# A change to a kernel

A Trainium2 kernel in Tile. Each change is traced through the code before it is run; then its result is given, and at the end why.

## The inputs

From the reference program:

~~~python
D_MODEL = 1024
BATCH = 1
SEQ = 256
DEPTH = 2
GROUP_WIDTH = D_MODEL // 4
N_GROUPS = 5
MIX_WIDTH = N_GROUPS * GROUP_WIDTH
POOL_WINDOWS = (2, 4, 8, 16)
POOL_CH = GROUP_WIDTH // len(POOL_WINDOWS)
CONV_WIDTH = 31
SHORT_CONV_WIDTH = 3
DIFF_HEADS = 4
DIFF_HEAD_DIM = GROUP_WIDTH // (2 * DIFF_HEADS)
MEM_HEADS = 4
MEM_HEAD_DIM = GROUP_WIDTH // MEM_HEADS
N_MEM = 256
Q_BLOCK = 128
PEER_HEADS = 8
PEER_N_KEYS = 128
PEER_N_EXPERTS = PEER_N_KEYS * PEER_N_KEYS
PEER_TOPK = 16
PEER_QUERY_DIM = 256
PEER_HALF = PEER_QUERY_DIM // 2
PEER_CHUNK = 128
EPS = 1e-6
IN_COLS = 10 * GROUP_WIDTH
IN_SPLITS = (GROUP_WIDTH, 3 * GROUP_WIDTH, 6 * GROUP_WIDTH, 9 * GROUP_WIDTH)
CHUNK = 64
N_MIXERS = 2
CONV_WIDTH_2 = 4
D_RNN = D_MODEL
LRU_BLOCKS = 8
LRU_BLOCK_W = D_RNN // LRU_BLOCKS
RG_C = 8.0
GDN_HEAD_DIM = 128
GDN_HEADS = max(4, D_MODEL // GDN_HEAD_DIM)
GDN_DK = GDN_HEAD_DIM
GDN_DV = GDN_HEAD_DIM
GDN_HK = GDN_HEADS * GDN_DK
GDN_HV = GDN_HEADS * GDN_DV
def setup_inputs(seed=0):
    out = dict(first_inputs(seed))
    for name, value in second_inputs(seed + 1).items():
        if name != "x":
            out[name + "_2"] = value
    return out
def setup_inputs(seed=0):
    import zlib
    import numpy as np
    out = dict(_drawn_inputs(seed))
    spreads = {}
    factors = {'conv_ln_g': 4.605,
     'conv_ln_b': 5.542,
     'diff_qk_norm': 3.674,
     'diff_subln': 5.76,
     'mem_norm': 3.932,
     'mem_qk_norm': 4.085,
     'norm_ffn': 7.346,
     'ada_b_2': 2.859,
     'norm_g_2': 7.913,
     'final_g_2': 8.646,
     'lru_conv_b_2': 8.0,
     'lru_gate_b_2': 24.492,
     'gdn_onorm_g_2': 32.459}
    for name, (base, spread) in spreads.items():
        noise = np.random.default_rng([zlib.crc32(name.encode()), seed]).standard_normal(out[name].shape)
        drawn = base * np.exp(spread * noise) if base else spread * noise
        out[name] = jnp.asarray(drawn.astype(out[name].dtype))
    for name, factor in factors.items():
        out[name] = (out[name] * factor).astype(out[name].dtype)
    return out
~~~

## The kernel

This version passes the check below. Parts that the changes do not touch are left out, as marked.

~~~python
import math
from collections import deque
from contextlib import ExitStack, contextmanager
import numpy as np
import concourse.bass as bass
import concourse.tile as tile
from concourse import mybir
F32 = mybir.dt.float32
F32R = mybir.dt.float32r
BF = mybir.dt.bfloat16
I32 = mybir.dt.int32
U32 = mybir.dt.uint32
AF = mybir.ActivationFunctionType
OP = mybir.AluOpType
AX = mybir.AxisListType
PSUM = bass.MemoryType.PSUM
L = 2
T = 256
# ... lines 19 to 45 left out
def pack(inp):
    cols = np.empty((128, NCOLS), np.float32)
    for (k, l), (o, w) in COLS.items():
        a = np.asarray(inp[k])
        a = a[l] if k not in ("c_2",) else a[0]
        if k in ("conv_dw", "sconv_w", "lru_conv_w_2", "gdn_conv_w_2"):
            taps = a.shape[0]
            a = a.reshape(taps, -1, 128).transpose(2, 1, 0)
        elif k in ("diff_qk_norm", "mem_qk_norm"):
            a = np.tile(a, (1, 128 // a.shape[1])).T
# ... lines 56 to 64 left out
def consts():
# ... lines 66 to 74 left out
    alibi = np.stack([-np.float32(2.0 ** (-2.0 * (h + 1))) * dist for h in range(4)], 1).astype(np.float32)
    return pool, alibi
class K:
# ... lines 78 to 86 left out
        self.seq, self.raws, self.tiles = [], deque(), deque()
# ... lines 88 to 101 left out
    def setup(self):
# ... lines 103 to 105 left out
        row = self.ring.tile([128, D], F32, name="raw", bufs=RAW)
# ... lines 107 to 120 left out
        for n in range(2):
            self.mm(self.g0[n], self.triu[0:1, :], row[0:1, n * 512:(n + 1) * 512])
# ... lines 123 to 141 left out
                self.tc.tile_pool(name="sm", bufs=2) as self.sm:
# ... lines 143 to 153 left out
    def row(self, k, l=0):
# ... lines 155 to 174 left out
    def spawn(self, g):
        self.bg.append(g)
    def pump(self, n=1):
        for _ in range(n):
# ... lines 179 to 186 left out
    def fill(self):
        self.credit = min(self.credit + self.rate, 2 * self.rate)
        for lane in (self.bg, self.slow):
            for _ in range(len(lane)):
                if self.credit <= 0:
                    return
                g = lane.popleft()
# ... lines 194 to 199 left out
    def drain(self):
        while self.slow:
            self.fill()
        while self.bg:
            self.pump()
    def together(self, gens):
        q = deque(gens)
        while q:
# ... lines 208 to 215 left out
    def step(lane):
        while lane:
            try:
                next(lane[0])
                return
            except StopIteration:
                lane.popleft()
    def ps(self, dt=F32):
        return self.pp.tile([128, 512], dt, name="ps")
    def mm(self, out, lhsT, rhs, start=True, stop=True, skip=False):
        self.nc.tensor.matmul(out, lhsT, rhs, start=start, stop=stop, skip_group_check=skip)
    def mm3(self, out, a, b, start, stop, skip=False):
        self.mm(out, a[0], b[0], start, False, skip)
        self.mm(out, a[0], b[1], False, False, skip)
        self.mm(out, a[1], b[0], False, stop, skip)
    def tr(self, out, in_):
        self.nc.tensor.transpose(out, in_, self.ident)
    def evac(self, out, in_, scale=None, eng=None):
# ... lines 234 to 236 left out
        if eng == "act":
            if scale is None:
                self.nc.scalar.activation(out, in_, AF.Copy)
            else:
                self.nc.scalar.activation(out, in_, AF.Copy, scale=scale)
        elif scale is None:
            self.nc.vector.tensor_copy(out, in_)
        else:
            self.nc.vector.tensor_scalar(out, in_, scale, None, op0=OP.mult)
    def split(self, x, h, l, low="vector", later=None, dve=False):
        if dve:
            self.nc.vector.tensor_copy(h, x)
        else:
            self.nc.scalar.activation(h, x, AF.Copy)
# ... lines 251 to 258 left out
    def advance(self, ahead=2, later=None, dve=False):
        n = len(self.seq)
        later = self.later if later is None else later
        while self.parted < min(n, self.used + ahead):
# ... lines 263 to 270 left out
    def load(self, upto):
        while self.loaded < upto:
# ... lines 273 to 279 left out
    def clear(self, l):
# ... lines 281 to 284 left out
        src = zero[:, None, :].to_broadcast([128, 4, 256])
# ... lines 286 to 313 left out
    def gemm_T(self, xT, arr, i):
        v = self.ps().rearrange("p (j t) -> p j t", j=2)
        for j in range(2):
# ... lines 317 to 321 left out
            for n, (k, x) in enumerate(pairs):
                self.mm(v[:, j, :], w[0][:, k, :], x[:, k, :], k == 0 and x is xT[0], False)
                if n % 4 == 3:
                    self.tick()
            for k in range(8):
                self.mm(v[:, j, :], w[1][:, k, :], xT[0][:, k, :], False, k == 7)
# ... lines 328 to 330 left out
    def gemm_tok(self, xT, arr, i):
        v = self.ps().rearrange("p (c n) -> p c n", c=2)
        for kh in range(2):
            w = [t.rearrange("p (k n) -> p k n", n=256) for t in self.weight(arr, i + kh)]
            for p, x in ((0, xT[0]), (0, xT[1]), (1, xT[0])):
                for c in range(2):
                    for k in range(4):
                        self.mm(v[:, c, :], x[:, 4 * kh + k, c * 128:(c + 1) * 128], w[p][:, k, :],
# ... lines 339 to 341 left out
    def wide(self, zT, order, arr, slots=None):
        acc = [[self.ps() for n in range(2)] for c in range(2)]
        last = len(order) - 1
        def mm(o, c, n, w, p, z):
            for k in range(2):
                b = order[o] if slots is None else slots[order[o]]
                self.mm(acc[c][n], z[:, 2 * b + k, c * 128:(c + 1) * 128],
                        w[p].rearrange("p (k n) -> p k n", n=512)[:, k, :],
                        o + k + p == 0 and z is zT[0], o == last and k == 1 and p == 1)
        def wait(o):
            while self.ready is not None and order[o] not in self.ready:
                self.tick()
        three = ((0, zT[0]), (0, zT[1]), (1, zT[0]))
        for o in range(last):
            wait(o)
            for n in range(2):
                w = self.weight(arr, 2 * o + n)
                for p, z in three:
                    for c in range(2):
                        mm(o, c, n, w, p, z)
# ... lines 362 to 364 left out
        def tail():
            for c in range(2):
                for n in range(2):
                    for p, z in three:
                        mm(last, c, n, w[n], p, z)
# ... lines 370 to 375 left out
    def absorb(self, c, n):
        acc, gate = self.acc
        s = slice(n * 512, (n + 1) * 512)
# ... lines 379 to 385 left out
    def enter(self, xs, g, out, shift=None, between=None):
        nc = self.nc
        ss = [self.tp.tile([128, 5], F32, name="abq") for c in range(2)]
        half = [slice(n * 512, (n + 1) * 512) for n in range(2)]
# ... lines 390 to 392 left out
        def square(c, n):
            q = ss[c]
            nc.scalar.activation(junk, self.x[:, c, half[n]], AF.Square, accum_out=q[:, n:n + 1])
            if shift is not None:
                nc.gpsimd.tensor_mul(xs[:, c, half[n]], self.x[:, c, half[n]], g[:, half[n]])
            if n:
                nc.scalar.activation(q[:, 3:4], q[:, 1:2], AF.Sqrt, bias=q[:, 2:3], scale=1.0 / D)
        def bias(c):
            nc.vector.tensor_scalar(ss[c][:, 2:3], ss[c][:, 0:1], 1.0 / D, EPS, op0=OP.mult, op1=OP.add)
        def scale(c, ns=(0, 1)):
            rs = ss[c][:, 4:5]
            if 0 in ns:
                nc.vector.reciprocal(rs, ss[c][:, 3:4])
# ... lines 406 to 419 left out
        def chain():
# ... lines 421 to 424 left out
            bias(0)
# ... lines 426 to 429 left out
            scale(0, [0])
            yield
            add(1, 1)
            bias(1)
            square(1, 1)
            scale(0, [1])
# ... lines 436 to 440 left out
            while calls[0] < 7:
                yield
            scale(1)
# ... lines 444 to 446 left out
        with self.ordered("DVE", "Activation", "PE", "Pool"):
            if between is None:
                for _ in chain():
# ... lines 450 to 453 left out
                for _ in t1:
# ... lines 455 to 458 left out
            else:
# ... lines 460 to 474 left out
                while todo or low:
# ... lines 476 to 479 left out
    def rsqrt(self, ss, n, shape, name, pool=None):
        pool = pool or self.sm
        sd = pool.tile(shape, F32, name=name + "s")
        self.nc.scalar.activation(sd, ss, AF.Sqrt, bias=self.eps, scale=1.0 / n)
        rs = pool.tile(shape, F32, name=name + "r")
        self.nc.vector.reciprocal(rs, sd)
        return rs
    def rsq(self, ss, n, shape, name, pool=None):
        v = self.nc.vector
        m, y, t = [(pool or self.sm).tile(shape, F32, name=name + k) for k in "myt"]
# ... lines 490 to 503 left out
    def rms(self, x, n, name, junk):
        ss = self.sm.tile([128, 2], F32, name=name + "q")
        self.nc.scalar.activation(junk[:, 0, :n], x[:, 0, :], AF.Square, accum_out=ss[:, 0:1])
        self.nc.vector.scalar_tensor_tensor(junk[:, 1, :n], x[:, 1, :], 1.0, x[:, 1, :], op0=OP.mult, op1=OP.mult,
                                            accum_out=ss[:, 1:2])
# ... lines 509 to 511 left out
    def turn(self, xs, c, out, later=None, src=None):
        cs = slice(c * 128, (c + 1) * 128)
        for k4 in range(0, 8, 4):
            ps = self.ps()
            for k in range(4):
                self.tr(ps[:, k * 128:(k + 1) * 128], xs[:, c if src is None else src, (k4 + k) * 128:(k4 + k + 1) * 128])
            self.split(ps.rearrange("p (k t) -> p k t", k=4), out[0][:, k4:k4 + 4, cs], out[1][:, k4:k4 + 4, cs],
                       later=later)
            yield
    def bank(self):
        while self.live >= self.limit:
# ... lines 523 to 530 stand in the diff
        return t
    def headnorm(self, y, nh, hd, col, out, name):
        nc = self.nc
        n = 2 * nh
        v = y.rearrange("p c (h d) -> p (c h) d", d=hd)
        sq = self.wk.tile([128, n, hd], F32, name="sq" + name, bufs=1)
        nc.scalar.activation(sq, v, AF.Square)
        yield
        yield
        ss = self.sm.tile([128, n], F32, name="hs" + name)
        nc.vector.tensor_reduce(ss, sq, axis=AX.X, op=OP.add)
        yield 0.6
        rs = yield from self.rsq(ss, hd, [128, n], "hr" + name)
        nc.vector.tensor_mul(v, v, rs[:, :, None].to_broadcast([128, n, hd]))
        yield 0.6
        for _ in range(HWAIT[self.layer]):
            yield
        pt = yield from self.bank()
        for j in range(2):
            for c in range(2):
                self.tr(pt[:, j * T + c * 128:j * T + (c + 1) * 128], y[:, c, j * 128:(j + 1) * 128])
        yield
        nc.scalar.activation(out.rearrange("p j t -> p (j t)"), pt, AF.Copy, scale=col)
        self.free()
# ... lines 555 to 558 left out
    def slot(self, g):
        while ZSLOT[g] and not self.mdone:
            yield
        return 2 * ZSLOT[g]
    def mem_prep(self, l):
# ... lines 564 to 573 left out
        for c in range(2):
# ... lines 575 to 577 left out
            for _ in range(MWAIT):
                yield
            ss = self.tp.tile([128, 3], F32, name="abq")
            for n in range(2):
                junk = self.ps()
                nc.scalar.activation(junk, m[:, n * 512:(n + 1) * 512], AF.Square, accum_out=ss[:, n:n + 1])
# ... lines 584 to 592 left out
    def into_z(self, l, g, ps):
# ... lines 594 to 596 left out
        for j in range(2):
            self.nc.scalar.activation(zh[:, j, :], ps[:, j, :], AF.Copy, scale=gc[:, j:j + 1])
        yield
        for j in range(2):
            self.nc.vector.scalar_tensor_tensor(zl[:, j, :], ps[:, j, :], gc[:, j:j + 1], zh[:, j, :],
                                                op0=OP.mult, op1=OP.subtract)
        self.ready.add(g)
        yield 0.8
    def finish_tok(self, l, g, y):
        ss = self.sm.tile([128, 2], F32, name=f"ftq{g}")
        junk = self.wk.tile([128, 2, 256], F32, name=f"fsq{g}", bufs=1)
        for c in range(2):
            self.nc.scalar.activation(junk[:, c, :], y[:, c, :], AF.Square, accum_out=ss[:, c:c + 1])
# ... lines 610 to 614 left out
        ps = yield from self.bank()
        p = ps.rearrange("p (j t) -> p j t", j=2)
        for j in range(2):
            for c in range(2):
                self.tr(p[:, j, c * 128:(c + 1) * 128], y[:, c, j * 128:(j + 1) * 128])
        yield
        yield from self.into_z(l, g, p)
        self.free()
    def spread_rms(self, sq, name):
        ps = yield from self.bank()
        for c in range(2):
            for j in range(2):
                self.mm(ps[:, c:c + 1], sq[:, j, c * 128:(c + 1) * 128], self.ones, j == 0, j == 1)
        yield
        rs = yield from self.rsq(ps[:, 0:2], 256, [128, 2], name)
        self.free()
        bc = yield from self.bank()
        for c in range(2):
            self.mm(bc[:, c * 128:(c + 1) * 128], rs[:, c:c + 1].to_broadcast([128, 128]), self.ident)
        yield
        return bc
    def finish_T(self, l, g, y):
# ... lines 637 to 646 left out
        self.free()
# ... lines 648 to 652 left out
    def conv_mixer(self, l, gate, a, pw):
        nc = self.nc
        nc.scalar.activation(gate, gate, AF.Tanh, scale=0.5)
# ... lines 656 to 676 left out
        mu = yield from self.bank()
        for j in range(2):
            self.mm(mu[:, :T], mean, h[:, j, :], j == 0, j == 1)
        yield
        yield
        nc.vector.tensor_sub(h, h, mu[:, None, :T].to_broadcast([128, 2, T]))
        self.free()
# ... lines 684 to 694 left out
        nc.vector.tensor_mul(h, h, bc[:, None, :T].to_broadcast([128, 2, T]))
        self.free()
        yield 0.8
        for j in range(2):
            nc.scalar.activation(gate[:, j, :], h[:, j, :], AF.Tanh, bias=lgb[:, 2 + j:3 + j], scale=lgb[:, j:j + 1])
# ... lines 700 to 705 left out
        y = yield from self.bank()
        for j in range(2):
            for k in range(2):
                self.mm(y[:, j * T:(j + 1) * T], pw[:, k, j * 128:(j + 1) * 128], h[:, k, :], k == 0, k == 1)
# ... lines 710 to 712 left out
        self.free()
# ... lines 714 to 735 left out
    def pool_mixer(self, l, u, bd, poolm):
        yield
        pd = self.wk.tile([128, 2, T], F32, name="pd", bufs=1)
        ps = yield from self.bank()
        for j in range(2):
            for g in range(2):
                for c in range(2):
                    self.mm(ps[g * 64:(g + 1) * 64, j * T:(j + 1) * T], u[:, c, (2 * j + g) * 64:(2 * j + g + 1) * 64],
# ... lines 744 to 750 left out
        for j in range(2):
            self.mm(ps[:, j * T:(j + 1) * T], bd[:, j, :], pd[:, j, :])
# ... lines 753 to 756 left out
        self.free()
        yield
        yield from self.finish_T(l, 0, u)
    def lam(self, l):
        nc = self.nc
        lp = self.rowload("diff_lambda", l).rearrange("p (a b d) -> p a b d", a=2, b=2)
        pr = self.sm.tile([128, 2, 32], F32, name="lpr")
        self.tc.keep_in_program_order(nc.vector.tensor_mul(pr, lp[:, :, 0, :], lp[:, :, 1, :]))
        s = self.sm.tile([128, 2], F32, name="lps")
        nc.vector.tensor_reduce(s, pr, axis=AX.X, op=OP.add)
        e = self.sm.tile([128, 2], F32, name="lpe")
        self.tc.keep_in_program_order(nc.scalar.activation(e, s, AF.Exp))
        o = self.xp.tile([128, 1], F32, name="lam")
# ... lines 770 to 825 stand in the diff
            yield
        sq = self.wk.tile([128, 2, 256], F32, name="fsq2", bufs=1)
        o = V["o"]
        nc.scalar.activation(sq, o, AF.Square)
        yield
        yield
        ss = self.sm.tile([128, 8], F32, name="dss")
        nc.vector.tensor_reduce(ss, sq.rearrange("p c (h d) -> p (c h) d", d=64), axis=AX.X, op=OP.add)
        yield 0.6
        rs = yield from self.rsq(ss, 64, [128, 8], "dsr")
        nc.vector.tensor_scalar(rs, rs, 1.0 - (0.8 - 0.6 * math.exp(-0.3 * l)), None, op0=OP.mult)
        ov = o.rearrange("p c (h d) -> p (c h) d", d=64)
        nc.vector.tensor_mul(ov, ov, rs[:, :, None].to_broadcast([128, 8, 64]))
        yield 0.6
        nc.vector.tensor_mul(ov, ov, V["sub"][:, None, :].to_broadcast([128, 8, 64]))
        yield 0.6
        yield from self.finish_tok(l, 2, o)
    def mem_lane(self, units, lane, V):
        nc = self.nc
# ... lines 845 to 867 stand in the diff
            yield
        r = self.sm.tile([128, 8], F32, name="mr")
        nc.vector.reciprocal(r, V["sum"])
        yv = V["o"].rearrange("p c (h d) -> p (c h) d", d=64)
        nc.vector.tensor_mul(yv, yv, r[:, :, None].to_broadcast([128, 8, 64]))
        yield 0.7
        yield from self.finish_tok(l, 4, V["o"])
    def normed(self, V, key, y, nh, hd, col, name):
        out = self.wk.tile([128, 2, T], F32, name="T" + name, bufs=1)
        yield from self.headnorm(y, nh, hd, col, out, name)
        V[key] = out
# ... lines 879 to 884 left out
    def mixing(self, l):
# ... lines 886 to 889 left out
        self.limit, self.live, self.ready = BANKS, 0, set()
        xs = self.xp.tile([128, 2, D], F32, name="xs")
        xT = self.parts("xT")
        alibi = self.xp.tile([128, 2, 4, T], F32, name="alibi")
# ... lines 894 to 896 left out
        M, V = {"n": 0}, {"n": 0, "alibi": alibi}
        mk = []
        def keys():
            while not self.mready:
                self.tick()
            mk.append(self.kept(self.gemm_tok(self.mT, f"w_mem_kv{l}", 0), "mk"))
        def memory():
            self.spawn(self.normed(M, "k", mk[0], *mn, mq[:, 1:2], "mk"))
            M["v"] = self.kept(self.gemm_tok(self.mT, f"w_mem_kv{l}", 2), "mv")
            self.mdone = True
        def both():
            keys()
            memory()
        self.enter(xs, self.rowload("norm_mix", l) if l else self.g0, xT, None, both if l else None)
        nc.sync.dma_start(pw, A["conv_pw"][l].rearrange("(k p) n -> p k n", p=128))
        V["sub"] = self.rowload("diff_subln", l)
        nc.gpsimd.memset(bd, 0.0)
        for g in range(2):
            nc.sync.dma_start(bd[g * 64:(g + 1) * 64, :, g * 64:(g + 1) * 64],
                              A["pool_w"][l].rearrange("(j g) c d -> g c j d", g=2)[g])
# ... lines 917 to 923 stand in the diff
            if not l:
                self.spawn(self.mem_prep(l))
            V["lam"] = self.lam(l)
            gate = self.kept(self.gemm_T(xT, w, 0), "cgate")
            a = self.kept(self.gemm_T(xT, w, 2), "ca")
            self.spawn(self.conv_mixer(l, gate, a, pw))
            nc.sync.dma_start(alibi, A["alibi"].rearrange("(c p) g t -> p c g t", p=128))
            self.spawn(self.normed(V, "q", self.kept(self.gemm_tok(xT, w, 4), "dq"), *dn, dq[:, 0:1], "dq"))
            self.spawn(self.normed(V, "k", self.kept(self.gemm_tok(xT, w, 6), "dk"), *dn, dq[:, 1:2], "dk"))
            V["v"] = self.kept(self.gemm_tok(xT, w, 8), "dv")
            for i in range(2):
                self.spawn(self.diff_lane(units[i::2], f"d{i}", V))
            self.spawn(self.diff_end(l, V))
            self.spawn(self.normed(M, "q", self.kept(self.gemm_tok(xT, w, 10), "mq"), *mn, mq[:, 0:1], "mq"))
            if not l:
# ... lines 939 to 945 stand in the diff
            cg = self.kept(self.gemm_T(xT, w, 12), "scg")
            h = self.kept(self.gemm_T(xT, w, 14), "sh")
            self.spawn(self.sconv_mixer(l, cg, h, self.kept(self.gemm_T(xT, w, 16), "sbg")))
            self.spawn(self.pool_mixer(l, self.kept(self.gemm_tok(xT, w, 18), "pu"), bd, poolm))
            self.limit = WBANKS
            while self.live > WBANKS:
                self.tick()
            self.acc = self.wide(self.zT, ZORDER, f"w_out{l}", ZSLOT), None
        self.drain()
        self.tick, self.ready = self.pump, None
# ... lines 956 to 962 left out
    def outer(self, dst, a):
        o = 0
        for r0, r1, n in ((0, 1, 16), (1, 2, 8), (2, 4, 5), (4, 8, 3), (8, 16, 1)):
            m = r1 - r0
            d = dst[:, :, o:o + m * n].rearrange("p a (m n) -> p a m n", n=n)
            self.nc.vector.tensor_tensor(d, a[:, :, 0, r0:r1, None].to_broadcast([128, 2, m, n]),
                                         a[:, :, 1, None, 0:n].to_broadcast([128, 2, m, n]), op=OP.add)
            o += m * n
    def route(self, s, at, val):
        nc, sm = self.nc, self.sm
# ... lines 973 to 991 left out
        nc.vector.tensor_tensor(oh, pf[:, :, None].to_broadcast([128, 16, 54]),
                                self.iota[:, None, 0:54].to_broadcast([128, 16, 54]), op=OP.is_equal)
        yield
        nc.scalar.activation(best[:, 0:16], best[:, 0:16], AF.Exp, bias=best[:, 16:17], accum_out=best[:, 17:18])
        nc.vector.tensor_mul(oh, oh, cand[:, 1, None, :].to_broadcast([128, 16, 54]))
        yield
        nc.vector.tensor_reduce(af, oh, axis=AX.X, op=OP.add)
        nc.vector.reciprocal(best[:, 17:18], best[:, 17:18])
# ... lines 1000 to 1002 left out
    def slots(self, at, val, ix):
        nc, sm = self.nc, self.sm
        w = sm.tile([128, 16, 54], F32, name="oh", bufs=1).rearrange("p a b -> p (a b)")
        f = w[:, :256].rearrange("p (j n) -> p j n", j=2)
        for j, n in enumerate((14, 7)):
            i = w[:, 256 + 128 * j:384 + 128 * j].bitcast(U32)
            nc.vector.tensor_scalar(i, at, n, 127, op0=OP.logical_shift_right, op1=OP.bitwise_and)
            nc.scalar.activation(f[:, j, :], i, AF.Copy)
            yield
        ps = self.ps()
        for j, x in enumerate((f[:, 0, :], f[:, 1, :], val)):
            self.tr(ps[:, j * 128:(j + 1) * 128], x)
        for j in range(3):
            nc.scalar.activation(ix[j], ps[:, j * 128:(j + 1) * 128], AF.Copy)
# ... lines 1017 to 1021 left out
    def peer(self, l):
# ... lines 1023 to 1037 left out
        with tc.tile_pool(name="vp", bufs=2) as self.wk, tc.tile_pool(name="xv", bufs=1) as self.xp:
            self.spawn(self.adas() if l else self.mem_prep(1))
# ... lines 1040 to 1042 left out
    def experts(self, l, xT, big, skT, sc0, sc1):
        nc, sm = self.nc, self.sm
# ... lines 1045 to 1048 left out
        def scores(h, q_):
            qT = big[:, 120 + h % 4 * 2:122 + h % 4 * 2, :]
            nc.scalar.activation(qT, q_, AF.Copy)
            yield
            ps = self.ps().rearrange("p (c n) -> p c n", c=2)
            for c in range(2):
                for j in range(2):
                    self.mm(ps[:, c, j * 128:(j + 1) * 128], qT[:, j, c * 128:(c + 1) * 128], skT[:, 2 * h + j, :])
            yield
            nc.scalar.activation(sc0[:, h].rearrange("p j k -> p (j k)"), ps[:, 1, :], AF.Copy)
            s = big[:, 104 + h, :]
            nc.scalar.activation(s, ps[:, 0, :], AF.Copy)
# ... lines 1061 to 1063 left out
        def routing():
# ... lines 1065 to 1069 left out
            for h in range(H):
                while len(heads) <= h:
                    yield
                at = sm.tile([128, 16], U32, name="at", bufs=H)
# ... lines 1074 to 1080 left out
            for h in range(H):
                if h < H - 1:
                    load(h + 1)
                k = slice(16 * h, 16 * h + 16)
# ... lines 1085 to 1087 left out
        def scatter():
            i1T, i2T, gT = ix
            held, done = deque(), deque()
            def hots(g):
                o2, o1 = [sm.tile([128, 4, 128], F32, name=n) for n in ("o2", "o1")]
                for q in range(4):
                    t = slice(4 * g + q, 4 * g + q + 1)
# ... lines 1095 to 1097 left out
            def sums():
                g, o1, o2 = held.popleft()
                ps = self.ps().rearrange("p (q n) -> p q n", q=4)
                for q in range(4):
                    self.mm(ps[:, q, :], o2[:, q, :], o1[:, q, :])
                done.append((g, ps))
            def into():
# ... lines 1105 to 1108 left out
                if e < 128:
                    nc.scalar.activation(v[:, e:, :], ps[:, e:, :], AF.Copy)
# ... lines 1111 to 1113 left out
            while not routed:
# ... lines 1115 to 1123 left out
            while held or done:
# ... lines 1125 to 1139 left out
        def tick():
# ... lines 1141 to 1144 left out
            while evac:
# ... lines 1146 to 1163 left out
        while rt or sct:
# ... lines 1165 to 1174 left out
    def v_pass(self, l, big):
# ... lines 1176 to 1178 left out
        def mm(e, ch, cl, w, c, ns=range(2)):
            cs = slice(c * 128, (c + 1) * 128)
            for x, p in ((ch, 0), (cl, 0), (ch, 1)):
                for n in ns:
                    self.mm(acc[c][n], x[:, cs], w[p][:, n * 512:(n + 1) * 512],
                            e == 0 and x is ch and not p, e == 127 and p == 1)
# ... lines 1185 to 1195 left out
        for e in range(128):
# ... lines 1197 to 1200 left out
            if e < END[l]:
                for c in range(2):
                    mm(e, ch, cl, w, c)
# ... lines 1204 to 1207 left out
        def tail():
# ... lines 1209 to 1213 left out
            with self.ordered("PE"):
                for t, c, n in order:
                    mm(*t, c, [n])
# ... lines 1217 to 1222 left out
    def ada(self, i):
# ... lines 1224 to 1228 left out
        tiles = deque()
# ... lines 1230 to 1237 left out
        for n in range(3):
# ... lines 1239 to 1251 left out
            for m in range(2):
                s = slice(m * 512, (m + 1) * 512)
# ... lines 1254 to 1259 left out
                self.mm(ps[0:1, :], self.ones, acc[:, s])
# ... lines 1261 to 1265 left out
    def softplus(self, out, u, shape, name):
        nc, sm = self.nc, self.sm
        e = sm.tile(shape, F32, name=name + "e")
        nc.scalar.activation(e, u, AF.Abs)
        nc.scalar.activation(e, e, AF.Exp, scale=-1.0)
        z = sm.tile(shape, F32, name=name + "z")
# ... lines 1272 to 1274 left out
        nc.vector.reciprocal(z, z)
        nc.vector.tensor_mul(z, z, e)
        z2 = sm.tile(shape, F32, name=name + "y")
        nc.vector.tensor_mul(z2, z, z)
        p = sm.tile(shape, F32, name=name + "p")
# ... lines 1280 to 1301 left out
    def lru(self):
        nc, A, xp, wk = self.nc, self.A, self.xp, self.wk
        self.rate = LTICK
        self.limit, self.live, self.ready = LBANKS, 0, set()
# ... lines 1306 to 1331 left out
        def half(m):
# ... lines 1333 to 1335 left out
            for j in range(4):
                while ("x", 2 * m + j // 2) not in done or (m and "exp" not in done):
                    yield
                b = b0 + j
                ps = yield from self.bank()
                for k in range(2):
                    self.mm(ps[:, k * T:(k + 1) * T], gw[:, k, b, :], xb[:, b, :])
                yield
                yield
                nc.scalar.activation(rg[:, j, :], ps[:, 0:T], AF.Sigmoid, bias=gb[:, b:b + 1])
                nc.scalar.activation(ig[:, j, :], ps[:, T:], AF.Tanh, bias=gh[:, b:b + 1], scale=0.5)
                self.free()
# ... lines 1348 to 1350 left out
            for i in range(2):
                s = slice(2 * i, 2 * i + 2)
                nc.vector.scalar_tensor_tensor(xv[:, s], ig[:, s], 1.0, xv[:, s], op0=OP.add, op1=OP.mult)
                yield 0.7
            while "decay" not in done:
# ... lines 1356 to 1358 left out
            for j in range(4):
                b = b0 + j
                nc.scalar.activation(a[:, j, :], rg[:, j, :], AF.Exp, scale=sp[:, b:b + 1])
                nc.scalar.activation(th[:, j, :], rg[:, j, :], AF.Tanh, scale=sh[:, b:b + 1])
                yield
            nc.scalar.activation(th, th, AF.Sqrt, scale=0.25)
# ... lines 1365 to 1368 left out
            for i in range(2):
                s = slice(2 * i, 2 * i + 2)
# ... lines 1371 to 1378 left out
                while ("z", n) not in done:
                    yield
                ts = slice(2 * n, 2 * n + 2)
# ... lines 1382 to 1387 left out
        self.spawn(decay())
        for n in range(4):
            ps = self.gemm_T(hT, "lru_in", 2 * n)
            self.spawn(conv(n, self.taps(ps, cw[:, 8 * n:8 * n + 8], cb[:, 2 * n:2 * n + 2], LFIRST)))
            if n % 2:
                self.spawn(half(n // 2))
        for n in range(4):
            ps = self.gemm_T(hT, "lru_in", 8 + 2 * n)
            t = wk.tile([128, 2, T], F32, name="lth")
            nc.scalar.activation(t, ps, AF.Tanh, scale=0.5)
            nc.vector.scalar_tensor_tensor(zs[:, 2 * n:2 * n + 2, :], t, 1.0, ps, op0=OP.add, op1=OP.mult)
            done.add(("z", n))
        self.limit = 4
        while self.live > 4:
# ... lines 1402 to 1409 left out
    def taps(self, ps, w, bias=None, first="act"):
# ... lines 1411 to 1413 left out
        nc.scalar.activation(p[:, :, 3:], ps, AF.Copy)
        def rest(out):
            for j in range(2):
                b = 0.0 if bias is None else bias[:, j:j + 1]
                s = w[:, 4 * j + 3:4 * j + 4]
                if first == "act":
                    nc.scalar.activation(out[:, j, :], p[:, j, 3:], AF.Identity, scale=s, bias=b)
# ... lines 1421 to 1430 left out
    def twice_silu(self, out, y, name):
        t = self.wk.tile(list(y.shape), F32, name=name)
        self.nc.scalar.activation(t, y, AF.Tanh, scale=0.5)
# ... lines 1434 to 1437 left out
    def gdn(self):
        nc, A, xp, wk, sm = self.nc, self.A, self.xp, self.wk, self.sm
        self.rate = GTICK
        self.limit, self.live, self.ready = GBANKS, 0, set()
# ... lines 1442 to 1445 left out
        quads = [slice(32 * a, 32 * a + 32) for a in range(4)]
# ... lines 1447 to 1460 left out
        at = [xp.tile([128, D], F32, name="gat0"), xp.tile([128, D], F32, name="gat")]
# ... lines 1462 to 1464 left out
        V = {}
        done = set()
        def consts():
# ... lines 1468 to 1477 left out
            pin(nc.scalar.activation(strilr, stril, AF.Copy))
            pin(nc.scalar.activation(identr, self.ident, AF.Copy))
            nc.vector.tensor_scalar(negr, stril[:, None, :].to_broadcast([128, 4, 128]), -32768.0, None, op0=OP.mult)
        def q4(ap):
            return ap.rearrange("p (q n) -> p q n", q=4)
        def col4(t):
            return t[:, :, None].to_broadcast([128, 4, 128])
        def tokens():
# ... lines 1486 to 1489 left out
            pab = yield from self.bank()
# ... lines 1491 to 1495 left out
            nc.scalar.activation(abT, pab[0:16, :T], AF.Copy)
# ... lines 1497 to 1505 left out
            for c in range(2):
                nc.vector.tensor_add(u[:, c, :], ab[c][:, 0:8], dtb)
                nc.scalar.activation(beta[:, c, :], ab[c][:, 8:16], AF.Tanh, scale=0.5)
            self.free()
# ... lines 1510 to 1514 left out
            nc.scalar.activation(ea, alog, AF.Exp)
            yield
            nc.vector.tensor_scalar(ea, ea, -1.0, None, op0=OP.mult)
            nc.vector.tensor_mul(g, g, ea[:, None, :].to_broadcast([128, 2, 8]))
            for _ in range(TWAIT):
# ... lines 1520 to 1522 left out
            pg = yield from self.bank()
            for c in range(2):
                self.mm(pg[:, c * 8:c * 8 + 8], self.triu, g[:, c, :])
            self.mm(pg[:, 16:24], stril, g[:, 0, :])
# ... lines 1527 to 1529 left out
            nc.scalar.activation(eg, pg[:, 0:24].rearrange("p (a b) -> p a b", b=8), AF.Exp)
            self.free()
# ... lines 1532 to 1538 left out
        def qk(which, n, conv):
# ... lines 1540 to 1545 left out
            for _ in range(QWAIT):
                yield
            if hg not in nb:
                nb[hg] = None
                nb[hg] = yield from self.bank()
            while nb[hg] is None:
                yield
            for j in range(2):
                r = quads[2 * which + j]
                nc.tensor.matmul(nb[hg][r, :T], sel[:, n % 2, :], y[:, j, :], start=(hg, which) not in once,
                                 stop=(hg, which) in once, tile_position=(0, r.start))
# ... lines 1557 to 1559 left out
        def norms(hg):
            while squares[hg] < 8:
                yield
            ps = nb[hg]
            hs = slice(4 * hg, 4 * hg + 4)
            ss = wk.tile([128, T], F32, name="gss", bufs=1)
            nc.scalar.activation(ss, ps[:, :T], AF.Copy)
            yield
            yield
            for c in range(2):
                self.tr(ps[:, T + c * 128:T + (c + 1) * 128], ss[:, c * 128:(c + 1) * 128])
# ... lines 1571 to 1574 left out
            self.free()
# ... lines 1576 to 1579 left out
            nc.vector.reciprocal(V["nk", hg], y[:, :, 0, :])
# ... lines 1581 to 1583 left out
            while "tokens" not in done:
                yield
            nc.vector.tensor_mul(V["brk", hg], V["beta"][:, :, hs], V["rk", hg])
            dk = xp.tile([128, 4], F32, name=f"gdk{hg}")
            nc.vector.tensor_mul(dk, V["rk", hg][:, 0, :], V["eg"][:, 2, hs])
            yield 0.2
            done.add(("norms", hg))
            for c in range(2):
                self.spawn(inverse(hg, c))
            pt = yield from self.bank()
            for q in range(4):
                self.tr(pt[:, q * 128:(q + 1) * 128], kq[:, 4 * hg + q, 0, 0:128])
# ... lines 1596 to 1601 left out
            self.free()
            done.add(("kd", hg))
        def vals(n, conv):
# ... lines 1605 to 1607 left out
            pt = yield from self.bank()
            for j in range(2):
                for c in range(2):
                    self.tr(pt[:, j * T + c * 128:j * T + (c + 1) * 128], y[:, j, c * 128:(c + 1) * 128])
# ... lines 1612 to 1623 left out
        def inverse(hg, c):
            cs, hs = slice(c * 128, (c + 1) * 128), slice(4 * hg, 4 * hg + 4)
# ... lines 1626 to 1671 left out
            for lev in range(1, 5):
# ... lines 1673 to 1678 left out
                for q in range(4):
                    for r in quads:
                        nc.tensor.matmul(pp[r, 0, q, :], mt[r, q, r], even(Xd[r, q:q + 1, :]), start=True, stop=True,
                                         tile_position=(r.start, r.start))
# ... lines 1683 to 1687 left out
                for q in range(4):
                    for r in quads:
                        nc.tensor.matmul(pp[r, 1, q, :], XTd[r, q, :], P[r, q, :], start=True, stop=True,
                                         tile_position=(r.start, r.start))
# ... lines 1692 to 1698 left out
            X = wk.tile([64, 4, 64], F32, name="gX")
# ... lines 1700 to 1707 left out
            for a in (0, 64):
                lo, hi = slice(a, a + 32), slice(a + 32, a + 64)
                for q in range(4):
                    nc.tensor.matmul(pp[hi, 0, q, :], mt[lo, q, hi], Xd[lo, q, :], start=True, stop=True,
                                     tile_position=(a, a + 32))
# ... lines 1713 to 1719 left out
            for a in (0, 64):
                lo, hi = slice(a, a + 32), slice(a + 32, a + 64)
                for q in range(4):
                    if not a:
                        nc.tensor.matmul(pp[hi, 1, q, :], XTd[hi, q, :], P[hi, q, :], start=True, stop=True,
                                         tile_position=(a + 32, a + 32))
                    nc.tensor.matmul(pp[lo, 1, q, :], P[hi, q, :], XTd[hi, q, :], start=True, stop=True,
                                     tile_position=(a + 32, a))
# ... lines 1728 to 1806 left out
        def ends(hg, c):
            while heads[hg, c] < 4 or "z" not in done:
                yield
            hs = slice(4 * hg, 4 * hg + 4)
# ... lines 1811 to 1858 left out
        self.limit = 4
# ... lines 1860 to 1864 left out
    def final(self, out):
# ... lines 1866 to 1882 left out
        def scale(c):
# ... lines 1884 to 1983 left out
def layout(inputs):
    inp = {k: np.asarray(v) for k, v in inputs.items()}
    cols, rows = pack(inp)
    pool, alibi = consts()
# ... lines 1988 to 2023 left out
~~~

## The check

Each version is built for the chip and then run in the instruction-level simulator with its race detector on. The run must end, and the outputs must be finite and agree with the reference within bounds. A version can fail by a data race, a semaphore race, a deadlock, NaN or inf, wrong values, a read of memory that it has not written, or a refusal by the build. The simulator fills memory that was never written with NaN and refuses most reads of bytes that still belong to an earlier tile. Tile gives a tile its slot at its first write; tiles of one tag take their slots in the order in which the code first writes them, while other ready work may be reordered; a deadlock over slots is found when the kernel is built.

## Change 1, to the kernel above

~~~diff
--- before.py
+++ after.py
@@ -523,8 +523,13 @@
             yield
         self.live += 1
         return self.ps()
-    def free(self):
-        self.live -= 1
+    def banks(self, n):
+        while self.live + n > self.limit:
+            yield
+        self.live += n
+        return [self.ps() for _ in range(n)]
+    def free(self, n=1):
+        self.live -= n
     def kept(self, ps, name, eng="act"):
         t = self.wk.tile([128, 2, 256], F32, name=name, bufs=1)
         self.evac(t, ps, eng=eng)
@@ -770,56 +775,66 @@
         nc.vector.tensor_sub(o, e[:, 0:1], e[:, 1:2])
         nc.vector.tensor_scalar(o, o, 0.8 - 0.6 * math.exp(-0.3 * l), None, op0=OP.add)
         return o
-    def attend(self, ps, a, v, h, o, lane):
-        for k in range(2):
-            self.tr(ps[:, k * 128:(k + 1) * 128], a[:, k * 128:(k + 1) * 128])
-        yield
-        yield
-        aT = self.wk.tile([128, T], F32, name="aT" + lane, bufs=1)
-        self.nc.scalar.activation(aT, ps[:, :T], AF.Copy)
-        yield
-        yield
-        for k in range(2):
-            self.mm(ps[:, T:T + 64], aT[:, k * 128:(k + 1) * 128], v[:, k, h * 64:(h + 1) * 64], k == 0, k == 1)
-        yield
-        yield
-        self.nc.vector.tensor_copy(o[:, h * 64:(h + 1) * 64], ps[:, T:T + 64])
-        self.free()
-        yield 0.15
+    def attend(self, ps, a, v, h0, o, lane):
+        n = a.shape[1]
+        for h in range(n):
+            for k in range(2):
+                i = 2 * (h % 2) + k
+                self.tr(ps[h // 2][:, i * 128:(i + 1) * 128], a[:, h, k * 128:(k + 1) * 128])
+            if h % 2:
+                yield
+        yield
+        aT = self.wk.tile([128, n, 2, 128], F32, name="aT" + lane, bufs=1)
+        for m in range(n // 2):
+            self.nc.scalar.activation(aT[:, 2 * m:2 * m + 2], ps[m].rearrange("p (h k t) -> p h k t", h=2, k=2), AF.Copy)
+        yield
+        yield
+        out = ps[1 if n == 2 else 0]
+        for h in range(n):
+            for k in range(2):
+                self.mm(out[:, h * 64:(h + 1) * 64], aT[:, h, k, :], v[:, k, (h0 + h) * 64:(h0 + h + 1) * 64], k == 0, k == 1)
+        yield
+        yield
+        self.nc.vector.tensor_copy(o[:, h0 * 64:(h0 + n) * 64], out[:, :n * 64])
+        self.free(2)
+        yield 0.1 * n
     def diff_lane(self, units, lane, V):
         nc = self.nc
         scale = 32.0 ** -0.5
         while "q" not in V or "k" not in V:
             yield
-        for c, h in units:
-            hs = slice(h * 32, (h + 1) * 32)
-            ps = yield from self.bank()
-            pv = ps.rearrange("p (j t) -> p j t", j=2)
-            for j in range(2):
-                nc.tensor.matmul(pv[:, j, :], V["q"][hs, j, c * 128:(c + 1) * 128], V["k"][hs, j, :], start=True,
-                                 stop=True, tile_position=(h * 32, 0))
-            yield
-            yield
-            s = self.wk.tile([128, 2, T], F32, name="ds" + lane, bufs=1)
-            nc.vector.scalar_tensor_tensor(s, pv, scale, V["alibi"][:, c, h, None, :].to_broadcast([128, 2, T]),
-                                           op0=OP.mult, op1=OP.add)
-            yield 0.7
-            t = self.sm.tile([128, 6], F32, name="dt" + lane)
-            nc.vector.tensor_reduce(t[:, 0:2], s, axis=AX.X, op=OP.max, negate=True)
-            yield 0.6
-            for j in range(2):
-                nc.scalar.activation(s[:, j, :], s[:, j, :], AF.Exp, bias=t[:, j:j + 1], accum_out=t[:, 2 + j:3 + j])
-            yield
-            yield
-            nc.vector.reciprocal(t[:, 4:6], t[:, 2:4])
-            yield 0.1
-            nc.vector.tensor_scalar(s[:, 1, :], s[:, 1, :], t[:, 5:6], V["lam"], op0=OP.mult, op1=OP.mult)
-            yield 0.3
-            a = self.wk.tile([128, T], F32, name="da" + lane, bufs=1)
-            nc.vector.scalar_tensor_tensor(a, s[:, 0, :], t[:, 4:5], s[:, 1, :], op0=OP.mult, op1=OP.subtract)
-            yield 0.4
-            yield from self.attend(ps, a, V["v"], h, V["o"][:, c, :], lane)
-            V["n"] += 1
+        for c, h0 in units:
+            ps = yield from self.banks(2)
+            pv = [p.rearrange("p (j t) -> p j t", j=2) for p in ps]
+            for i in range(2):
+                hs = slice((h0 + i) * 32, (h0 + i + 1) * 32)
+                for j in range(2):
+                    nc.tensor.matmul(pv[i][:, j, :], V["q"][hs, j, c * 128:(c + 1) * 128], V["k"][hs, j, :], start=True,
+                                     stop=True, tile_position=(hs.start, 0))
+                yield
+            yield
+            s = self.wk.tile([128, 2, 2, T], F32, name="ds" + lane, bufs=1)
+            t = self.sm.tile([128, 2, 6], F32, name="dt" + lane)
+            for i in range(2):
+                nc.vector.scalar_tensor_tensor(s[:, i], pv[i], scale,
+                                               V["alibi"][:, c, h0 + i, None, :].to_broadcast([128, 2, T]),
+                                               op0=OP.mult, op1=OP.add)
+                yield 0.7
+                nc.vector.tensor_reduce(t[:, i, 0:2], s[:, i], axis=AX.X, op=OP.max, negate=True)
+                yield 0.6
+                for j in range(2):
+                    nc.scalar.activation(s[:, i, j, :], s[:, i, j, :], AF.Exp, bias=t[:, i, j:j + 1],
+                                         accum_out=t[:, i, 2 + j:3 + j])
+            yield
+            for i in range(2):
+                yield
+                nc.vector.reciprocal(t[:, i, 4:6], t[:, i, 2:4])
+                nc.vector.tensor_scalar(s[:, i, 1, :], s[:, i, 1, :], t[:, i, 5:6], V["lam"], op0=OP.mult, op1=OP.mult)
+                nc.vector.scalar_tensor_tensor(s[:, i, 0, :], s[:, i, 0, :], t[:, i, 4:5], s[:, i, 1, :],
+                                               op0=OP.mult, op1=OP.subtract)
+                yield 0.8
+            yield from self.attend(ps, s[:, :, 0, :], V["v"], h0, V["o"][:, c, :], lane)
+            V["n"] += 2
     def diff_end(self, l, V):
         nc = self.nc
         while V["n"] < 8:
@@ -845,23 +860,30 @@
         scale = 64.0 ** -0.5
         while "q" not in V or "k" not in V:
             yield
-        for c, h in units:
-            j, hs = h // 2, slice((h % 2) * 64, (h % 2) * 64 + 64)
-            ps = yield from self.bank()
-            self.mm(ps[:, :T], V["q"][hs, j, c * 128:(c + 1) * 128], V["k"][hs, j, :])
-            yield
-            yield
-            mx = self.sm.tile([128, 1], F32, name="mmx" + lane)
-            nc.vector.tensor_reduce(mx, ps[:, :T], axis=AX.X, op=OP.max, negate=True)
-            nc.vector.tensor_scalar(mx, mx, scale, None, op0=OP.mult)
-            yield 0.4
-            a = self.wk.tile([128, T], F32, name="da" + lane, bufs=1)
-            i = c * 4 + h
-            nc.scalar.activation(a, ps[:, :T], AF.Exp, bias=mx, scale=scale, accum_out=V["sum"][:, i:i + 1])
-            yield
-            yield
-            yield from self.attend(ps, a, V["v"], h, V["o"][:, c, :], lane)
-            V["n"] += 1
+        for c in units:
+            ps = yield from self.banks(2)
+            for h in range(4):
+                j, hs = h // 2, slice((h % 2) * 64, (h % 2) * 64 + 64)
+                self.mm(ps[h % 2][:, j * T:(j + 1) * T], V["q"][hs, j, c * 128:(c + 1) * 128], V["k"][hs, j, :])
+                if h % 2:
+                    yield
+            yield
+            mx = self.sm.tile([128, 4], F32, name="mmx" + lane)
+            a = self.wk.tile([128, 4, T], F32, name="da" + lane, bufs=1)
+            for j in range(2):
+                m = mx[:, 2 * j:2 * j + 2]
+                nc.vector.tensor_reduce(m, ps[j].rearrange("p (h t) -> p h t", h=2), axis=AX.X, op=OP.max, negate=True)
+                nc.vector.tensor_scalar(m, m, scale, None, op0=OP.mult)
+                yield 0.8
+                for k in range(2):
+                    h, i = 2 * k + j, 2 * j + k
+                    nc.scalar.activation(a[:, h, :], ps[j][:, k * T:(k + 1) * T], AF.Exp, bias=mx[:, i:i + 1],
+                                         scale=scale, accum_out=V["sum"][:, c * 4 + h:c * 4 + h + 1])
+            yield
+            yield
+            yield
+            yield from self.attend(ps, a, V["v"], 0, V["o"][:, c, :], lane)
+            V["n"] += 4
     def mem_end(self, l, V):
         nc = self.nc
         while V["n"] < 8:
@@ -917,7 +939,7 @@
         M["sum"] = self.sm.tile([128, 8], F32, name="msm", bufs=1)
         M["o"] = self.wk.tile([128, 2, 256], F32, name="mo", bufs=1)
         V["o"] = self.wk.tile([128, 2, 256], F32, name="do", bufs=1)
-        units = [(c, h) for c in range(2) for h in range(4)]
+        units = [(c, h) for c in range(2) for h in (0, 2)]
         w = f"w_in{l}"
         self.tick = self.fill
         with self.ordered(*MPIN):
@@ -939,7 +961,7 @@
                 keys()
                 memory()
             for i in range(2):
-                self.spawn(self.mem_lane(units[i::2], f"m{i}", M))
+                self.spawn(self.mem_lane([i], f"m{i}", M))
             self.spawn(self.mem_end(l, M))
             poolm = self.xp.tile([128, 2, D], F32, name="xs").rearrange("p c (g t) -> p c g t", g=4)
             nc.sync.dma_start(poolm, A["poolm"].rearrange("(c p) g t -> p c g t", p=128))
~~~

### Trace

1. The hunks in order.
- `banks(n)` is added and `free` takes `n`. Touches the counter `self.live` and PSUM tag `ps`.
- `attend` takes two banks and `n` heads; `aT` grows to [128, n, 2, 128]; it ends in `free(2)`.
- `diff_lane` handles two heads per unit; `ds` becomes [128,2,2,T], `dt` [128,2,6]; `da` leaves the diff lanes.
- `mem_lane` handles four heads per unit; `mmx` [128,4], `da` [128,4,T].
- `units` becomes 4 pairs.
- `mem_lane` gets `[i]`.

2. Units and counts. `units` = (0,0),(0,2),(1,0),(1,2). Lane d0 takes `units[0::2]` = (0,0),(1,0); d1 takes (0,2),(1,2). Four units at `V["n"] += 2` give 8, which `while V["n"] < 8` expects. Mem lanes: m0 has c=0, m1 has c=1, `+= 4` each, 8 in total. Every (c, head) is covered once.

3. Can the trace-time counter stall? `banks(2)` waits `while self.live + n > self.limit`, and takes both banks at once, so no lane holds one bank while waiting for a second. Each `banks(2)` is paired with one `free(2)` in `attend`. Other `free()` calls keep n=1. Progress needs `limit >= 2`. `limit` falls to `WBANKS` before `wide`, and a lane may request its pair after that. The values of `BANKS` and `WBANKS` are left out. Peak `live` stays bounded by `limit` through the same comparison, so the counted holders of tag `ps` do not grow.

4. Diff score matmuls. For h0=0: i=0 gives `hs` 0:32 into `pv[0]`, i=1 gives 32:64 into `pv[1]`. For h0=2: 64:96 and 96:128. `tile_position=(hs.start, 0)` equals the operands' start partition. Do different row tiles write one bank? The Trainium skill, "PSUM — Partial Sum Buffer", states that writes from different row tiles of one tiling mode into one bank and quadrant collide. Here both j of one head share a row tile and a bank, and the other head has its own bank. Both `start=True` groups are single matmuls, so a cleared bit loses nothing.

5. Diff softmax. `s[:, i]` is [128,2,T], written from `pv[i]` (the one PSUM input) and `alibi[:, c, h0+i]`, with h0+i in 0..3. `t[:, i, 0:2]` is written by the reduce before the Exp reads it as bias; `accum_out` fills `t[:, i, 2:4]`; the reciprocal fills `4:6`. The combine now writes `s[:, i, 0, :]` in place from `s[:, i, 0, :]` and `s[:, i, 1, :]`: output and first input are the same elements, the second input is disjoint. `attend` receives `s[:, :, 0, :]`, shape [128,2,T], so n=2.

6. `attend` with n=2. h=0 gives i=0,1 and h=1 gives i=2,3, all in `ps[0]`, columns 0:512. These overwrite head h0's scores, whose only reader, the first `scalar_tensor_tensor`, was traced earlier on the same tile; Tile orders that overwrite. The copy views `ps[0]` as (h k t), index 2h+k, the same as `i = 2 * (h % 2) + k`. `out = ps[1]`: h=0 writes columns 0:64 with start at k=0 and stop at k=1, then h=1 writes 64:128. Does the second start damage the first group? It clears bits only, and the first group is finished, since matmuls complete in program order according to the Trainium skill, "TensorE: Matmul & The Clock Gate". The v columns run `(h0+h)*64`, last 192:256. The final copy moves `out[:, :128]` to `o[:, 0:128]` or `o[:, 128:256]`, all written bytes.

7. Mem score matmuls. h=0: j=0, rows 0:64, `ps[0][:, 0:256]`. h=1: j=0, rows 64:128, `ps[1][:, 0:256]`. h=2: j=1, rows 0:64, `ps[0][:, 256:512]`. h=3: j=1, rows 64:128, `ps[1][:, 256:512]`. Each bank sees a single row tile among these writes. Bank b holds heads b and b+2.

8. Does the max match its head? In the later loop j names the bank. `mx[:, 2j+k]` is the negated max of `ps[j]` half k, which is head 2k+j. The Exp uses `h, i = 2 * k + j, 2 * j + k`: (j=0,k=1) gives h=2, i=1, input `ps[0][:, 256:512]`; (j=1,k=0) gives h=1, i=2, input `ps[1][:, 0:256]`. Both agree with step 7. `sum` columns c*4+h cover 0..7, the (c h) order that `mem_end` reads.

9. `attend` with n=4. Heads 0,1 transpose into `ps[0]`, heads 2,3 into `ps[1]`; (h=3,k=1) gives i=3, columns 384:512. All four Exps were traced before, and they read the scores into `a`. The copies m=0,1 fill `aT[:, 0:2]` and `aT[:, 2:4]`. `out = ps[0]`: the matmuls overwrite columns 0:256, which held transposed head 0. The m=0 copy reads that tile before in trace order, so the write waits on it; head 0's matmul also depends on that copy through `aT`. The result `out[:, :256]` goes to `o[:, 0:256]`.

10. Row tiles across phases. Transposes (full array) follow the row-tiled score matmuls into the same bank. Between them lies a chain through other engines: score, then DVE or ACT read, then `s` or `a`, then the transpose. For `ps[0]`, n=2, the first transpose reads `s[:, 0, 0]`, derived from `pv[0]`. For mem `ps[0]`, transposing head 1 comes after head 0's transpose, and overwrites columns that the reduce and Exps read first. ACT and DVE on one bank are serialized by Tile within a tile.

11. Can slots of `ps` deadlock? Tile gives the slot at first write, in written order. `ps[1]` is first written one `yield` after `ps[0]` in the diff lane, so a GEMM tile can come between. A main GEMM tile is released by `kept`'s evacuation, which needs nothing from the lane. During `wide`, four accumulators wait on the lanes, and the lanes are held to `WBANKS`. The pool depth and `MPIN` are left out. The counted holders in written order never exceed `limit`, as bounded in step 3; the main GEMM's and `mem_prep`'s tiles come on top.

12. SBUF growth in `wk`, per partition. Diff lane: before ds 2 + da 1 + aT 1 = 4 KiB; now ds 4 + aT 2 = 6 KiB. Mem lane: before da 1 + aT 1 = 2 KiB; now 4 + 4 = 8 KiB. Growth is 2×2 + 2×6 = 16 KiB. That is not small, but the pool declarations are left out and the total cannot be formed. The bufs=1 tags `ds`, `da`, `aT` are reused only by their own lane, in sequence.

13. Weighing. Indices, bank use and counts agree at every traced point, and no certain fault appears in the printed lines. The open risks are the 16 KiB growth (a build refusal) and `WBANKS` below 2 or a slot cycle (a hang); both rest on unseen constants. The riskiest new access is the matmul into `out = ps[1 if n == 2 else 0]` over transposed data for n=4, closed by the earlier `activation(aT[:, 2 * m:2 * m + 2], ps[m]...)` on the same tile. The version is expected to pass.

Verdict before the run: it passes the check (chance of passing: 70 in 100).

### Result

The version passed the check. It also gave the right result on a Trainium2 chip.

## Why change 1 passed

A near version failed with a data race:

~~~text
PsumBankConflict: PSUM bank conflict (core 0): PE WRITE(ps_1450) and the earlier PE WRITE(ps_1450) both use PSUM bank 3, partitions 0-31, and nothing orders them: the earlier instruction is PE instruction #699 and engine PE is only synchronized with PE instructions through #696. PSUM collision: two Tensor Engine matmuls from different row tiles (stationary operands at SBUF partitions 0 and 64, tiling mode 64x128) write the same PSUM bank quadrant (partitions 0-127 and 0-127) without ordering. The PE array runs different row tiles of one tiling mode concurrently; on trn2 this is NRT error 1004 (PSUM_COLLISION) at 4 or more fp32 columns per matmul and silently wrong sums at 1-2 columns.
[cut]
~~~

From that version to this one:

~~~diff
--- before.py
+++ after.py
@@ -865,5 +865,5 @@
             for h in range(4):
                 j, hs = h // 2, slice((h % 2) * 64, (h % 2) * 64 + 64)
-                self.mm(ps[j][:, (h % 2) * T:(h % 2 + 1) * T], V["q"][hs, j, c * 128:(c + 1) * 128], V["k"][hs, j, :])
+                self.mm(ps[h % 2][:, j * T:(j + 1) * T], V["q"][hs, j, c * 128:(c + 1) * 128], V["k"][hs, j, :])
                 if h % 2:
                     yield
@@ -876,8 +876,8 @@
                 nc.vector.tensor_scalar(m, m, scale, None, op0=OP.mult)
                 yield 0.8
-                for h in (2 * j, 2 * j + 1):
-                    i = c * 4 + h
-                    nc.scalar.activation(a[:, h, :], ps[j][:, (h % 2) * T:(h % 2 + 1) * T], AF.Exp, bias=mx[:, h:h + 1],
-                                         scale=scale, accum_out=V["sum"][:, i:i + 1])
+                for k in range(2):
+                    h, i = 2 * k + j, 2 * j + k
+                    nc.scalar.activation(a[:, h, :], ps[j][:, k * T:(k + 1) * T], AF.Exp, bias=mx[:, i:i + 1],
+                                         scale=scale, accum_out=V["sum"][:, c * 4 + h:c * 4 + h + 1])
             yield
             yield
~~~

The exposed place is the score matmuls of `mem_lane`. `hs` gives even heads the stationary rows 0:64 and odd heads the rows 64:128, two row tiles. The deciding rule is in the Trainium skill, "PSUM — Partial Sum Buffer", and in the message: TensorE writes from different row tiles of one tiling mode must not share a bank quadrant unordered, even at disjoint columns, and the message shows that the PE queue alone does not order them.

The near version wrote `ps[j][:, (h % 2) * T:(h % 2 + 1) * T]`. Head 0 (rows 0:64) went to `ps[0][:, 0:256]` and head 1 (rows 64:128) to `ps[0][:, 256:512]`, back to back. That fits the message: one tile `ps_1450`, bank 3, stationary partitions 0 and 64, mode 64x128. The message names no heads; it is likely heads 0 and 1, or 2 and 3. At 256 columns per matmul it predicts error 1004 on trn2 (not run).

This version writes `ps[h % 2][:, j * T:(j + 1) * T]`: `ps[0]` takes heads 0 and 2, both rows 0:64, and `ps[1]` takes heads 1 and 3, both rows 64:128. The line `h, i = 2 * k + j, 2 * j + k` follows the new layout, so each Exp gets its own head's scores and max. The kernel before the change used one bank per head.

The trace in hindsight. Step 7 decided it, with the rule cited in step 4: "Each bank sees a single row tile among these writes". Step 8 closed the matching index map. Step 13 named the `out` matmul as the riskiest access; the near version points to the bank choice of the score matmuls instead. Steps 3, 11 and 12 rested on left-out lines (`BANKS`, `WBANKS`, `MPIN`, the pool declarations). The result settles those doubts: the 16 KiB of growth (2×2 + 2×6) fits, the build found no slot deadlock, and no lane waited forever on `banks(2)`.

To carry over. When a change packs several heads into shared PSUM banks, list for each bank the start partition of every matmul's stationary operand, and check that unordered writers of one bank quadrant in one tiling mode share a row tile; disjoint columns do not protect them. Then recheck the head-to-bank map in every reader.
